# A change to a kernel

A Trainium2 kernel in raw Bass. Each change is traced through the code before it is run; then its result is given, and at the end why.

## The inputs

From the reference program:

~~~python
D_MODEL = 1024
BATCH = 1
SEQ = 512
DEPTH = 2
CHUNK = 64
NORM_EPS = 1e-6
FFN_HALF = 0.5
D_FF = 2816
A_HEAD_DIM = 64
A_WIDTH = D_MODEL // 2
A_HEADS = A_WIDTH // A_HEAD_DIM
W_LORA = 64
A_LORA = 64
G_LORA = 128
GN_EPS = 64e-5
A_PROJ = 3 * A_WIDTH + W_LORA + A_LORA + G_LORA
A_SPLITS = (A_WIDTH, 2 * A_WIDTH, 3 * A_WIDTH, 3 * A_WIDTH + W_LORA,
            3 * A_WIDTH + W_LORA + A_LORA)
B_WIDTH = D_MODEL // 2
B_BLOCKS = 8
B_BLOCK_DIM = B_WIDTH // B_BLOCKS
CONV_WIDTH = 4
LRU_C = 8.0
IN_PROJ = A_PROJ + 2 * B_WIDTH
C_HEAD_DIM = 64
C_HEADS = D_MODEL // C_HEAD_DIM
C_WIDTH = C_HEADS * C_HEAD_DIM
Q_BLOCK = 128
HEAD_DIM = 64
A_GROUPS = 4
A_WIDTH_2 = A_GROUPS * HEAD_DIM
A_CHUNK = 128
B_HEADS = 4
B_WIDTH_2 = B_HEADS * HEAD_DIM
RET_CHUNK = 128
ROPE_BASE = 10000.0
C_HEADS_2 = 8
C_KV_HEADS = 2
C_WIDTH_2 = C_HEADS_2 * HEAD_DIM
C_KV_WIDTH = C_KV_HEADS * HEAD_DIM
CMP_BLOCK = 32
CMP_STRIDE = 16
SEL_BLOCK = 64
N_SEL = 8
WINDOW = 512
CONV_WIDTH_2 = 3
def setup_inputs(seed=0):
    out = dict(first_inputs(seed))
    for name, value in second_inputs(seed + 1).items():
        if name != "x":
            out[name + "_2"] = value
    return out
def setup_inputs(seed=0):
    import zlib
    import numpy as np
    out = dict(_drawn_inputs(seed))
    spreads = {}
    factors = {'l0_k_k': 3.532, 'l0_gate_a_b': 8.0, 'l0_gate_x_b': 8.0}
    for name, (base, spread) in spreads.items():
        noise = np.random.default_rng([zlib.crc32(name.encode()), seed]).standard_normal(out[name].shape)
        drawn = base * np.exp(spread * noise) if base else spread * noise
        out[name] = __import__('jax').numpy.asarray(drawn.astype(out[name].dtype))
    for name, factor in factors.items():
        out[name] = (out[name] * factor).astype(out[name].dtype)
    return out
~~~

## The kernel

This version passes the check below. Parts that the changes do not touch are left out, as marked.

~~~python
import numpy as np
import concourse.bass as bass
from concourse import mybir
from contextlib import ExitStack
F32 = mybir.dt.float32
F32R = mybir.dt.float32r
ALU = mybir.AluOpType
ACT = mybir.ActivationFunctionType
AX = mybir.AxisListType.X
T = 512
D = 1024
DFF = 2816
# ... lines 13 to 46 left out
def constants():
# ... lines 48 to 56 left out
    c["first"] = (i32 // 2 == j32 // 2) & (i32 % 2 < 1) & (j32 % 2 >= 1)
# ... lines 58 to 94 left out
FFN1, MIX0, FFN2, FFN3, MIX1, FFN4, HYB0, CONV0, HYB1, CONV1 = range(10)
# ... lines 96 to 108 left out
class Waits:
    def __init__(self, engine, handles, table):
        self.engine, self.handles, self.table, self.passed = engine, handles, table, {}
    def wait_ge(self, *events):
        for event in events:
# ... lines 114 to 116 left out
            if self.passed.get(name, 0) < count:
                self.passed[name] = count
                self.engine.wait_ge(self.handles[name], count)
class Ring:
# ... lines 121 to 123 left out
    def plan(self, name, *ended, hold=False, group=None):
        group = group or self.all
        at = self.at.get(group, 0)
        while group[at % len(group)] in self.held:
            at += 1
        i = group[at % len(group)]
        self.at[group] = at + 1
        self.where[name], self.former[name], self.ended[i] = i, self.ended[i], ended
        if hold:
            self.held.add(i)
    def release(self, name):
        self.held.discard(self.where[name])
    def __getitem__(self, name):
        return self.buffers[self.where[name]]
    def before(self, *name):
        return self.former[name]
MIX0_TILES = [12, 4, 5, 6, 7, 0, 1, 2, 3, 8, 9, 10, 11, 13, 14, 15, 16, 17, 18, 19, 20, 21]
# ... lines 141 to 147 stand in the diff
LRU_CHUNK_AT = {(0, 4): [(2, 1)], (0, 5): [(2, 2)], (0, 6): [(2, 3)], (1, 0): [(3, 1)], (1, 1): [(3, 2)],
                (1, 2): [(3, 3)], (1, 4): [(2, 4), (3, 4)]}
INVERSE_AT = {at: n for n, at in enumerate([(0, 4), (0, 5), (0, 6)] + [(1, i) for i in range(7)]
                                         + [(2, i) for i in range(4)])}
STEPS_INV, STEPS_CHUNK, STEPS_NORM = 14, 7, 5
def recurrence_steps():
    for c in range(4):
        for i in range(4 if c == 0 else 0, STEPS_CHUNK):
            if (c, i) in INVERSE_AT:
                yield "inverse", 1, INVERSE_AT[c, i]
            yield "chunk", c, i
            if c and 0 < i <= STEPS_NORM:
                yield "norm", c - 1, i - 1
            for j, part in LRU_CHUNK_AT.get((c, i), ()):
                yield "lru", j, part
    for i in range(STEPS_NORM):
        yield "norm", 3, i
def out_order(kt, early):
    if not early:
        for m in range(8):
            for k in range(kt):
                yield m, k, k == 0, k == kt - 1
        return
    rest = [k for k in range(kt) if k not in early]
    for ks in (early, rest):
        for m in range(4):
            for k in ks:
                yield m, k, k == early[0], k == rest[-1]
    for m in range(4, 8):
        for k in range(kt):
            yield m, k, k == 0, k == kt - 1
EARLY_OUT = {1: [4, 5, 6, 7], 4: [0, 1, 2, 3, 4, 5, 6], 6: [0, 1, 2, 3, 4, 5, 6], 8: [0, 1, 2, 3, 4, 5, 6]}
GAINS = {FFN1: "l0_ffn1_pre_g", MIX0: "l0_mix_pre_g", FFN2: "l0_ffn2_pre_g", FFN3: "l1_ffn1_pre_g",
         MIX1: "l1_mix_pre_g", FFN4: "l1_ffn2_pre_g"}
LN_NEXT = {HYB0: ("ln1_g_20", "ln1_b_20", 0, 3), CONV0: ("ln2_g_20", "ln2_b_20", 1, 0),
           HYB1: ("ln1_g_21", "ln1_b_21", 1, 3)}
# ... lines 184 to 200 left out
def build(nc, a, order, known):
    ctx = ExitStack()
    with ctx:
# ... lines 204 to 258 left out
        def hp(k, lo=0, hi=T):
# ... lines 260 to 294 left out
        def u8(x, rows=slice(0, 128), first=0, n=32):
            return x[rows].rearrange("p (u x) -> p u x", u=8)[:, :, first:first + n]
# ... lines 297 to 327 left out
        def ahead_of(s, i):
            return BASE[s] + max(8, i + AHEAD)
        boot_halves = [0, 0, 1, 2, 2, 3, 4, 5]
        def ahead_of_out(s, m):
            if s in EARLY_OUT:
# ... lines 333 to 336 left out
        def mixed(k):
            return (ah(4 + k), ah(k)) if k < 4 else hp(k)
        def ah_free(s):
            return [] if s == 0 else [("x", s, 7)] if s - 1 in (MIX0, MIX1, HYB0, HYB1) else [("out", s - 1, 7)]
        def rs_free(s):
            return [("ysc", s - 1, 6), ("ysc", s - 1, 7)] if s else []
        def hyb_done(s):
            return [("nsl", s, 3)]
        ps = Ring([b for b in banks])
        scr = Ring([SCR[:, i * T:(i + 1) * T] for i in range(5)])
        def plan_chunk(c):
            if c % 16 == 14 and c < 2 * N_ADA:
                ps.plan(("adamm", c // 16), ("mod", c // 16))
        def plan_first(s, name, ended, n=6):
            for i in range(n):
                ps.plan((name, s, i), ended(i))
            for c in range(n):
# ... lines 354 to 362 stand in the diff
                if n % 8 == 0:
                    plan_chunk(first_chunk + n // 8)
        def plan_next(s):
            for k in range(8):
                if s in (FFN1, MIX0, FFN2, FFN3, MIX1, FFN4):
                    if k:
                        scr.plan(("xq", s, k), ("xacc", s, k))
                elif s < 10:
                    scr.plan(("hx", s, k), ("hl", s, k))
        def plan_postnorm(s, first_chunk, kt):
            for m in range(8):
                if m:
                    scr.plan(("yq", s, m), ("yacc", s, m) if m < 7 else ("ysum", s))
            plan_out(s, first_chunk, kt, lambda m: ("y", s, m))
            ps.plan(("ysum0", s), ("yln0", s))
            ps.plan(("ysum", s), ("yln", s))
# ... lines 379 to 391 left out
        def plan_mix0():
# ... lines 393 to 395 left out
            def prep(j, q):
# ... lines 397 to 399 left out
                elif q == 1:
                    ps.plan(("kqmm", j), ("kqmax", j))
                    scr.plan(("cw", j), ("aacw", j), ("kcw", j), group=(3,))
                elif q == 2:
                    scr.plan(("ex", j), ("rex", j), group=(4,))
            plan_first(s, "proj", ended)
            ps.plan(("xsum", s), ("xln", s))
            for i in range(22):
# ... lines 408 to 410 left out
                if i < 14:
                    scr.plan(("pc0", i), ("pw0", i), group=(0, 1))
                if i in BONUS_SUMS_AT:
                    ps.plan(("bonmm", BONUS_SUMS_AT[i]), ("bon", BONUS_SUMS_AT[i]))
                for j, q in PREP_AT.get(i, ()):
                    prep(j, q)
            def lru(j, part):
# ... lines 418 to 420 left out
                elif part == 2:
                    scr.plan(("gq", j), ("gm2", j), group=(4,))
# ... lines 423 to 452 left out
            def norm(c, i):
                if i == 0:
                    ps.plan(("fmean", c), ("fy", c))
                elif i == 1:
                    scr.plan(("fq", c), ("fn", c), group=(4,))
# ... lines 458 to 460 left out
            for i in range(4):
                scr.plan(("inv", i), ("dd", 2 + i % 2, 5 + i // 2), group=(i,))
            for i in range(STEPS_INV):
                inverse(0, i)
                for j, part in LRU_AT.get(i, ()):
# ... lines 466 to 481 left out
        def plan_mix1():
# ... lines 483 to 491 left out
            def scores(n):
                for h in range(2):
                    ps.plan(("z", n, h), ("att", n, h), group=zs)
            scores(0)
            for half, group in ((0, (2, 3, 4, 5)), (1, (6, 7, 2, 3))):
                for c in range(4):
                    ps.plan(("vp", s, half, c), ("v", half, c), group=group)
            scores(1)
            for n in range(24):
                if n < 22:
                    scores(n + 2)
                if n % 3 == 1:
                    ps.plan(("ob", n // 3), ("al1", n // 3), group=outs)
            plan_postnorm(s, BASE[s] + 24, 8)
        def plan_ln(s, first_chunk, kt):
            plan_out(s, first_chunk, kt, lambda m: ("y0", s, m))
# ... lines 508 to 524 left out
        SCORES, BY_KEYS, OUTS = (0, 1, 2, 3), (4, 5, 6), (7,)
        def plan_hyb(s):
            def tokens(grp):
                for c in range(4):
                    if grp == 0:
                        ps.plan(("vp", s, grp, c), ("vb", s, c))
                    else:
                        ps.plan(("vp", s, grp, c), ("vs", s, c), group=BY_KEYS + OUTS)
            def pieces(at):
                for what, *x in HYB_PIECES.get(at, ()):
# ... lines 535 to 547 left out
                                ps.plan(("vcp", s, g), ("vc", s, g))
                    elif what == "rs":
                        for h in (2 * x[0], 2 * x[0] + 1):
                            ps.plan(("rs", s, h, x[1]), ("rd", s, h, x[1]))
                            scr.plan(("rdq", s, h, x[1]), ("rv", s, x[0], x[1]))
                    elif what == "rv":
                        if x[1] == 0:
                            ps.plan(("ret", s, x[0]), ("rety", s, x[0]), hold=True)
                    elif what == "rety":
                        ps.release(("ret", s, x[0]))
                    elif what == "gmean":
                        ps.plan(("gmean", s, x[0]), ("gy", s, x[0]))
                        scr.plan(("gq", s, x[0]), ("gnm", s, x[0]))
                    elif what == "gvar":
                        ps.plan(("gvar", s, x[0]), ("gln", s, x[0]))
                    elif what == "sgp":
# ... lines 564 to 570 stand in the diff
            for i in range(6, 15):
                ps.plan(("proj", s, i), ("pj", s, HYB_TILES[i]))
                pieces(i)
            def scores(m, part):
                for g in range(2):
                    ps.plan(("qk", s, m, part, g), ("e", s, m, part, g), group=SCORES)
            scores(0, 0)
            scores(0, 1)
            tokens(1)
            scores(0, 2)
            ps.plan(("proj", s, 15), ("pj", s, HYB_TILES[15]), group=OUTS)
# ... lines 582 to 587 stand in the diff
                        scores(m + 1, (i + 1) // 2)
                if m % 2:
                    for g in range(2):
                        ps.plan(("ptc", s, m // 2, g), ("ptcc", s, m // 2, g), group=BY_KEYS)
                else:
                    ps.plan(("so", s, m // 2), ("nsl", s, m // 2), group=OUTS)
            plan_ln(s, BASE[s] + 24, 8)
        for k in range(1, 8):
            scr.plan(("xq", FFN1, k), ("xacc", FFN1, k))
        for s in range(a["last"] + 1):
            if s in NAMES:
                plan_ffn(s)
            elif s == MIX0:
                plan_mix0()
            elif s == MIX1:
                plan_mix1()
            elif s in (HYB0, HYB1):
# ... lines 605 to 607 left out
        def tensor_program(e):
# ... lines 609 to 636 left out
            def project_first(s, wname, cols):
                for k in range(8):
                    hh, hl = hp(k)
                    halves = []
                    if k == 0 and s:
                        w.wait_ge(("hh0", s))
                        for i in range(6):
                            w.wait_ge(*ps.before("proj", s, i))
                            wh, wl, used = blocks(wname, k * 128, cols[i])
# ... lines 646 to 654 left out
                    else:
                        w.wait_ge(("hh", s, k))
                        for i in range(6):
                            if k == 0:
                                w.wait_ge(*ps.before("proj", s, i))
                            wh, wl, used = blocks(wname, k * 128, cols[i])
# ... lines 661 to 668 left out
            def project(s, i, wname, c0):
                w.wait_ge(*ps.before("proj", s, i))
                for k in range(8):
                    wmm(ps["proj", s, i][:], (wname, k * 128, c0), hp(k), k == 0, k == 7,
                        *([("proj", s, i)] if k == 7 else []))
            def project_tokens(s, grp, n, wname, c0):
                for k in range(8):
                    wh, wl, used = blocks(wname, k * 128, c0, 4)
                    for c in range(4):
                        if k == 0:
                            w.wait_ge(*ps.before("vp", s, grp, c))
                        hh, hl = hp(k, 128 * c, 128 * c + 128)
                        o = ps["vp", s, grp, c][:, 0:n]
                        e.matmul(o, hh, wh[:, 0:n], start=k == 0, stop=False)
                        e.matmul(o, hh, wl[:, 0:n], start=False, stop=False)
                        mm = e.matmul(o, hl, wh[:, 0:n], start=False, stop=k == 7)
                        done = ([("vp", s, grp, c)] if k == 7 else []) + (used if c == 3 else [])
                        if done:
                            mm.then_inc(pe_done.did(*done))
            def sum_of_squares(s):
                w.wait_ge(("xacc", s, 7), ("boot_pool",), ("cst",), *ps.before("xsum", s))
                e.matmul(ps["xsum", s][:], MEANM, ACC[:], start=True, stop=True).then_inc(pe_done.did(("xsum", s)))
            def halves_of_out(s, kt, half, k, wh, wl, used, hi, lo):
                cs = HALVES[half]
                o = (ps["out", s, 7] if half else ps["out70", s])[:, cs]
                e.matmul(o, wh, hi[:, cs], start=k == 0, stop=False)
                e.matmul(o, wh, lo[:, cs], start=False, stop=False)
                mm = e.matmul(o, wl, hi[:, cs], start=False, stop=k == kt - 1)
# ... lines 697 to 705 stand in the diff
                        w.wait_ge(ready(k))
                        tail.append((k, *blocks(wname, k * 128, m * 128), *pairs(k)))
                        if k < kt - TAIL:
                            halves_of_out(s, kt, 0, *tail[k])
                            halves_of_out(s, kt, 1, *tail[k])
                        continue
                    if first:
                        w.wait_ge(*ps.before("out", s, m))
                    w.wait_ge(ready(k))
                    wmm(ps["out", s, m][:], (wname, k * 128, m * 128), pairs(k), first, last,
                        *([("out", s, m)] if last else []))
                    if last and m == 4 and s >= HYB0:
# ... lines 718 to 723 stand in the diff
                    if half == 0 and s in ROOT_MEAN_SQUARE:
                        w.wait_ge(("yacc", s, 6), *ps.before("ysum0", s), *ps.before("ysum", s))
                        e.matmul(ps["ysum0", s][:, HALVES[0]], MEANM, ACC[:, HALVES[0]], start=True, stop=False)
                        e.matmul(ps["ysum", s][:, HALVES[1]], MEANM, ACC[:, HALVES[1]], start=True, stop=False)
                if s not in ROOT_MEAN_SQUARE:
                    return
                for half, cs in enumerate(HALVES):
                    w.wait_ge(("ysq", s, 7) if half else ("ysq70", s))
                    e.matmul((ps["ysum", s] if half else ps["ysum0", s])[:, cs], MEANM, scr["yq", s, 7][:, cs], start=False,
                             stop=True).then_inc(pe_done.did(("ysum", s) if half else ("ysum0", s)))
            def mean_and_squares(s):
                y7, q7 = out_of(s)[:, 7 * T:8 * T], scr["yq", s, 7]
                sums, squares = [ps["ysum0", s], ps["ysum", s]], [ps["yvar0", s], ps["yvar", s]]
                w.wait_ge(("ysqs", s, 6), *ps.before("yvar0", s), *ps.before("yvar", s))
                for half, cs in enumerate(HALVES):
# ... lines 739 to 750 left out
            def ffn(s):
# ... lines 752 to 757 left out
                project_out(s, n + "_w_out", NF, halves_ah, lambda k: ("al", s, k))
            def conv(s):
# ... lines 760 to 764 left out
                project_out(s, f"w_down_2{l}", NF, halves_ah, lambda k: ("al", s, k))
                mean_and_squares(s)
            def mix0(s):
# ... lines 768 to 783 left out
                for i in range(6, 22):
                    project(s, i, "l0_w_in", cols[i])
                    if i in BONUS_SUMS_AT:
                        j = BONUS_SUMS_AT[i]
# ... lines 788 to 790 left out
                    for j, q in PREP_AT.get(i, ()):
# ... lines 792 to 968 left out
                for i in range(STEPS_INV):
                    inverse(0, i)
                    for j, part in LRU_AT.get(i, ()):
# ... lines 972 to 990 left out
                project_out(s, "l0_w_out", 8, mixed, lambda k: ("ylo", 3) if k < 4 else ("ml", k))
            def mix1(s):
# ... lines 993 to 1061 left out
                project_out(s, "l1_w_out", 8, lambda k: (ah(k), ah(8 + k)), lambda k: ("al1", k))
            def hyb(s):
                l = (s - HYB0) // 2
# ... lines 1065 to 1068 left out
                def pieces(at):
                    for what, *x in HYB_PIECES.get(at, ()):
# ... lines 1071 to 1198 left out
                        w.wait_ge(("cpm", s, g), *ps.before("ptc", s, r, g))
                        for qt in range(4):
                            o = 128 * r + 32 * qt
                            mm = e.transpose(ps["ptc", s, r, g][0:32, 128 * qt:128 * qt + 128], H["PC"][g][:, o:o + 32],
                                             IDENT)
                        mm.then_inc(pe_done.did(("ptc", s, r, g)))
                def compressed_values(r):
                    w.wait_ge(("ptcc", s, r, 0), ("ptcc", s, r, 1), ("vc", s, 1))
                    for g in range(2):
                        p0 = 64 * g
                        mm = e.matmul(ps["so", s, r][p0:p0 + 64, :], H["VC"][:, p0:p0 + 64], H["PTC"][g][0:31, :],
                                      start=False, stop=True, skip_group_check=True)
                    mm.then_inc(pe_done.did(("cval", s, r)))
                scores(0, 0)
                scores(0, 1)
# ... lines 1214 to 1222 stand in the diff
                            scores(1, 0)
                        if i in (1, 3) and m < 7:
                            scores(m + 1, (i + 1) // 2)
                    if m % 2:
                        compressed_by_keys(m // 2)
# ... lines 1228 to 1235 stand in the diff
                stages[s](s)
        def scalar_program(e):
            w = Waits(e, handles, known)
            halved = [0]
            def halve_to(c):
                while halved[0] <= min(c, a["chunks"] - 1):
                    n = halved[0]
                    w.wait_ge(("raw", item_of(n)), *([("used", n - NSPL)] if n >= NSPL else []))
                    q, r = n % NSPL * 1024, item_of(n) % NRAW * 1024
                    e.activation(SPH[:, q:q + 1024], RAW[:, r:r + 1024], ACT.Copy).then_inc(hi_ready.did(("hi", n)))
                    halved[0] += 1
            def ln_exp_table():
                e.preload_act_table_set("natural_log_exp_and_others")
            def rsqrt_of(src, out, eps, scale, first, second, load=True):
                if load:
                    ln_exp_table()
                e.activation(out, src, ACT.Ln, bias=eps, scale=scale).then_inc(act_done.did(first))
                w.wait_ge(first)
# ... lines 1254 to 1257 left out
            def squares_of_out(s):
                for m in range(8):
                    halve_to(ahead_of_out(s, m))
# ... lines 1261 to 1281 left out
            def next_tile(s, k, free):
                if s > a["last"]:
                    return
                hi, lo = hp(k)
                if k == 0 and s:
                    w.wait_ge(free)
                    for half, cs in enumerate(HALVES):
# ... lines 1289 to 1292 left out
                        else:
                            if out_of(s - 1) is Yh and s > HYB0:
# ... lines 1295 to 1311 left out
            def x_of_norm(s, k, half, cs):
                gname, bname = (f"ln{1 + s % 2}_{g}_2{(s - HYB0) // 2}" for g in "gb")
# ... lines 1314 to 1318 left out
            def next_tiles(s):
                for k in range(8):
                    next_tile(s, k, ("out", s - 1, 7))
                    if k % 2:
                        halve_to(BASE[s] + 3 + k // 2)
            def ffn(s):
                if s == 0:
                    halve_to(BASE[s] + 6)
                rsqrt_of_x(s, *rs_free(s))
                for m in range(NF):
                    halve_to(ahead_of(s, 2 * m + 1))
# ... lines 1330 to 1336 left out
            def mix0(s):
# ... lines 1338 to 1386 left out
                for i in range(22):
                    halve_to(ahead_of(s, min(i, 17)))
# ... lines 1389 to 1399 left out
                    for j, q in PREP_AT.get(i, ()):
# ... lines 1401 to 1404 left out
                def lru(j, part):
# ... lines 1406 to 1433 left out
                    else:
                        w.wait_ge(("yb", 3 if j == 2 else j), ("proj", s, 21))
                        e.activation(hp(4 + j)[0], wk(GB[j]), ACT.Copy).then_inc(act_done.did(("mh", 4 + j)))
# ... lines 1437 to 1490 left out
                for i in range(STEPS_INV):
                    inverse(0, i)
                    for j, part in LRU_AT.get(i, ()):
# ... lines 1494 to 1496 left out
                    if i in HALVED_AT:
                        halve_to(ahead_of(s, HALVED_AT[i]))
# ... lines 1499 to 1514 left out
            def mix1(s):
                rsqrt_of_x(s, *rs_free(s))
                rcol = SCRX[:, 0:4]
                for i in range(6, 16):
                    halve_to(ahead_of(s, i - 4))
# ... lines 1520 to 1526 left out
                halve_to(ahead_of(s, 15))
# ... lines 1528 to 1548 left out
                for half in range(2):
                    halve_to(BASE[s] + 16 + 4 * half + 2 + AHEAD)
# ... lines 1551 to 1554 left out
                halve_to(BASE[s] + 23 + AHEAD)
# ... lines 1556 to 1566 left out
            def scaled_out(s, l, o, *free):
                Y = out_of(s)
# ... lines 1569 to 1572 left out
                for m in range(8):
                    if m < 7:
                        halve_to(ahead_of_out(s, m))
                    if m == 6:
                        ln_exp_table()
                    if m == 7:
                        for half, cs in enumerate(HALVES):
                            b = ps["out", s, 7] if half else ps["out70", s]
                            w.wait_ge(("out", s, 7) if half else ("out70", s))
                            e.activation(Y[:, 7 * T:8 * T][:, cs], b[:, cs], ACT.Copy, scale=modc(l, o, 7)).then_inc(
                                act_done.did(("y0", s, 7) if half else ("y070", s)))
# ... lines 1584 to 1589 left out
                    e.activation(Y[:, m * T:(m + 1) * T], ps["out", s, m][:], ACT.Copy, scale=modc(l, o, m)).then_inc(
                        act_done.did(("y0", s, m)))
# ... lines 1592 to 1596 left out
            def layer_norm(s):
                Y = out_of(s)
# ... lines 1599 to 1606 left out
                for k in range(8):
                    if Y is Ya:
                        next_tile(s + 1, k, ("out", s, 7))
                    if k or Y is Ya or s == a["last"]:
# ... lines 1611 to 1613 left out
                    if k == 0:
                        halve_to(ahead_of_out(s, 7))
                    if k % 2 and s < a["last"]:
                        halve_to(BASE[s + 1] + 3 + k // 2)
            def conv(s):
                l = (s - CONV0) // 2
                cwn, cbn = f"conv_w_2{l}", f"conv_b_2{l}"
                for m in range(NF):
                    halve_to(ahead_of(s, 2 * m + 1))
# ... lines 1623 to 1634 left out
            def hyb(s):
                l = (s - HYB0) // 2
# ... lines 1637 to 1644 left out
                def pieces(at):
                    for what, *x in HYB_PIECES.get(at, ()):
# ... lines 1647 to 1681 left out
                for i in range(6):
                    halve_to(ahead_of(s, i))
                    tile(i)
                halve_to(BASE[s] + 9 + AHEAD)
# ... lines 1686 to 1690 left out
                for i in range(6, 15):
                    halve_to(BASE[s] + i + 4 + AHEAD)
# ... lines 1693 to 1724 left out
                halve_to(BASE[s] + 21 + AHEAD)
# ... lines 1726 to 1730 left out
                for m in range(8):
# ... lines 1732 to 1739 left out
                    if m == 0:
                        halve_to(BASE[s] + 23 + AHEAD)
                    if 1 <= m <= 4:
                        k = m - 1
                        w.wait_ge(("vp", s, 1, 3), ("sgo", s, k) if k < 2 else ("gnl0", s, k - 2))
                        e.activation(hp(k)[0], wk((U + QB)[k]), ACT.Copy).then_inc(act_done.did(("out_hi", s, k)))
                    if m % 2:
                        r = m // 2
                        w.wait_ge(("cval", s, r))
                        e.activation(hp(4 + r)[0], ps["so", s, r][:], ACT.Copy).then_inc(act_done.did(("nsh", s, r)))
# ... lines 1750 to 1754 left out
            for k in range(8):
                next_tile(FFN1, k, ("boot_pool",))
                halve_to(boot_halves[k])
            w.wait_ge(("cst",))
            stages = [ffn, mix0, ffn, ffn, mix1, ffn, hyb, conv, hyb, conv]
            for s in range(a["last"] + 1):
                stages[s](s)
        def vector_program(e):
# ... lines 1763 to 1784 left out
            def halve_to(c):
                while halved[0] <= min(c, a["chunks"] - 1):
                    n = halved[0]
                    if n % 2 == 0 and 0 < n <= 2 * N_ADA:
                        ada(n // 2 - 1)
                    if n == 2 * N_ADA + 2:
                        mods(N_ADA // 8 - 1)
                    w.wait_ge(("hi", n))
                    q, r = n % NSPL * 1024, item_of(n) % NRAW * 1024
                    e.tensor_tensor(SPL[:, q:q + 1024], RAW[:, r:r + 1024], SPH[:, q:q + 1024].bitcast(F32),
                                    ALU.subtract).then_inc(lo_ready.did(("lo", n)))
                    halved[0] += 1
            def add_square(s, k):
                if s <= a["last"] and s in GAINS and k:
                    w.wait_ge(("xsq", s, k), *([("xacc", s, k - 1)] if k > 1 else []))
                    e.tensor_tensor(ACC[:], ACC[:], scr["xq", s, k], ALU.add).then_inc(dve_done.did(("xacc", s, k)))
            def next_tile(s, k, after_hx=None):
                if s > a["last"]:
                    return
                hi, lo = hp(k)
# ... lines 1805 to 1808 left out
                else:
                    t = scr["hx", s, k]
                    if s == HYB0 and k:
                        w.wait_ge(("x", s, k), ("mods",), *scr.before("hx", s, k))
                        x, g, b = xt(k), modc(0, 1, k), modc(0, 0, k)
                    elif k:
                        at = 16 * (s - 1 - HYB0)
                        w.wait_ge(("ysc", s - 1, k), ("mods",), *scr.before("hx", s, k))
                        x = (Yh if s == HYB1 else Ya)[:, k * T:(k + 1) * T]
# ... lines 1818 to 1824 left out
            def copies_of_out(s, *free):
                Y = out_of(s)
                for m in range(8):
                    halve_to(ahead_of_out(s, m))
# ... lines 1829 to 1840 left out
            def postnorm(s, gname):
                Y = out_of(s)
# ... lines 1843 to 1846 left out
                for half, cs in enumerate(HALVES):
# ... lines 1848 to 1853 left out
                    if s + 1 == HYB0 and s < a["last"]:
                        w.wait_ge(("x", s + 1, 0) if half else ("x0", s + 1), ("mods",), *scr.before("hx", s + 1, 0))
                        e.tensor_scalar(scr["hx", s + 1, 0][:, cs], x, modc(0, 1, 0), modc(0, 0, 0), ALU.mult,
                                        ALU.add).then_inc(dve_done.did(("hx", s + 1, 0) if half else ("hx0", s + 1)))
                scale(1)
                for k in range(8):
                    if k:
                        w.wait_ge(("ysc", s, k))
                        e.scalar_tensor_tensor(xt(k), Y[:, k * T:(k + 1) * T], pc(gname, k), xt(k), ALU.mult,
                                               ALU.add).then_inc(dve_done.did(("x", s + 1, k)))
                    if 0 < k < 7:
                        scale(k + 1)
                    if k:
                        add_square(s + 1, k - 1)
                    next_tile(s + 1, k)
                    if k % 2 and s < a["last"]:
                        halve_to(BASE[s + 1] + 3 + k // 2)
# ... lines 1871 to 1877 stand in the diff
                        dve_done.did(("gate", s, m)))
# ... lines 1879 to 1884 stand in the diff
                    e.tensor_tensor(al(m), g, ah(m).bitcast(F32), ALU.subtract).then_inc(dve_done.did(("al", s, m)))
                copies_of_out(s, ("proj", s, 2 * NF - 1))
                postnorm(s, NAMES[s] + "_post_g")
            def mix0(s):
                om = SCRX
                s1, s2 = om[:, 16:20], om[:, 20:24]
                lam = pc("l0_lambda", 0, 4)
                R, K, V, LO, GLO = [0, 1, 2, 3], [4, 5, 6, 7], [8, 9, 10, 11], 12, 13
                AA, KK, BON = [14, 15, 16, 17], [18, 19, 20, 21], [22, 23, 24, 25]
                XB, GB = [30, 31, 32, 33], [34, 35, 36, 37]
                LW, RM = rwkv["LW"], rwkv["RM"]
                MID, DD, DM, DE = rwkv["MID"], rwkv["DD"], rwkv["DM"], rwkv["DE"]
                e.tensor_scalar(om[:, 0:14], pc("l0_mu", 0, 14), -1.0, 1.0, ALU.mult, ALU.add).then_inc(
                    dve_done.did(("om",)))
                e.tensor_scalar(om[:, 28:32], pc("l0_k_a", 0, 4), 0.5, None, ALU.mult)
                e.tensor_scalar(om[:, 24:28], pc("l0_k_a", 0, 4), -0.5, 1.0, ALU.mult, ALU.add).then_inc(
# ... lines 1901 to 1916 left out
                def prep(j, q):
# ... lines 1918 to 1939 left out
                        w.wait_ge(("kmul", j))
                        e.tensor_tensor(wk(K[j]), wk(K[j]), kq, ALU.mult).then_inc(dve_done.did(("k1", j)))
                        w.wait_ge(("k1", j), ("pw0", 5 + j))
                        e.scalar_tensor_tensor(kq, wk(R[j]), pc("l0_r_k", j), wk(K[j]), ALU.mult, ALU.mult).then_inc(
                            dve_done.did(("rk_", j)))
                        e.scalar_tensor_tensor(wk(AA[j]), wk(AA[j]), 1.0, wk(KK[j]), ALU.add, ALU.mult).then_inc(
                            dve_done.did(("aa2", j)))
                    else:
                        w.wait_ge(("lwe", j), ("kk1", j), ("aa2", j))
                        e.scalar_tensor_tensor(wk(KK[j]), wk(KK[j]), -1.0, LW[j], ALU.mult, ALU.mult).then_inc(
                            dve_done.did(("kk2", j)))
                        w.wait_ge(("ex", j), ("rk_", j))
                        e.tensor_tensor(wk(R[j]), wk(R[j]), scr["ex", j], ALU.mult).then_inc(
                            dve_done.did(("rex", j)))
                        w.wait_ge(("enx", j))
                        e.tensor_tensor(wk(K[j]), wk(K[j]), cw, ALU.mult).then_inc(dve_done.did(("kcw", j)))
# ... lines 1956 to 1962 stand in the diff
                        e.tensor_tensor(scr["pc0", i], ps["proj", s, i][:], RS[:], ALU.mult).then_inc(
                            dve_done.did(("pe0", i)))
                    else:
                        e.tensor_tensor(wk((XB + GB)[i - 14]), ps["proj", s, i][:], RS[:], ALU.mult).then_inc(
                            dve_done.did(("pe0", i)))
                    if 1 <= i <= 14:
                        mix(i - 1)
                    if i == 5:
                        w.wait_ge(("lam_ln",), ("lam_max",))
                        e.tensor_tensor(s1, s1, s2, ALU.add).then_inc(dve_done.did(("lam_sp",)))
                        w.wait_ge(("lam_sp",))
                        e.tensor_scalar(s1, s1, -4.0, None, ALU.mult).then_inc(dve_done.did(("lam4",)))
                        w.wait_ge(("lam4",))
                        e.tensor_scalar(s2, s1, -1.0, None, ALU.mult).then_inc(dve_done.did(("lam8",)))
                    elif i == 15:
                        w.wait_ge(("glo_t",))
                        e.tensor_scalar(wk(GLO), wk(GLO), 1.0, 0.5, ALU.add, ALU.mult).then_inc(dve_done.did(("glo",)))
                    if i in BONUS_AT:
                        bonus(BONUS_AT[i])
                    for j, q in PREP_AT.get(i, ()):
# ... lines 1983 to 1985 left out
                def lru(j, part):
# ... lines 1987 to 2013 left out
                    else:
                        hi, lo = hp(4 + j)
# ... lines 2016 to 2018 left out
                S, MX, LV = rwkv["S"], rwkv["MX"], rwkv["LV"]
                Sv = S.rearrange("p (j v) -> p j v", j=4)
                strict, incl = LV[:, 0:128], LV[:, 128:256]
                first, diag = LV[:, 256:288], LV[:, 448:480]
# ... lines 2023 to 2026 left out
                def inverse(p, i):
# ... lines 2028 to 2034 left out
                    elif i == 1:
                        W2 = SCR[:, 0:2 * T].rearrange("p (c k f i x) -> p c k f i x", c=2, k=2, f=2, i=4)
                        for hf in range(2):
                            b = ps["ld", p, hf]
                            w.wait_ge(("ld", p), *([("dd", 0, 5), ("dd", 1, 5)] if p else []))
                            for o, k, mask in ((0, 1, first), (256, 0, LV[:, 288:320])):
# ... lines 2041 to 2118 left out
                for i in range(STEPS_INV):
                    inverse(0, i)
                    for j, part in LRU_AT.get(i, ()):
                        lru(j, part)
                    if i in FIRST_CHUNK_AT:
                        chunk(0, FIRST_CHUNK_AT[i])
                    if i in HALVED_AT:
                        halve_to(ahead_of(s, HALVED_AT[i]))
                for what, c, i in recurrence_steps():
                    if what == "inverse":
                        inverse(c, i)
                    elif what == "chunk":
                        chunk(c, i)
                    elif what == "lru":
                        lru(c, i)
                    else:
                        norm(c, i)
                copies_of_out(s)
# ... lines 2137 to 2143 stand in the diff
                SP = stick["SP"]
                def part(n, h):
                    o = AT_SP[n % 3]
                    return SP[n // 3 % 2][h][:, o:o + WIDTH[n % 3]]
                def low(n):
                    w.wait_ge(("z", n))
                    for h in range(2):
                        w.wait_ge(*([("sum", n - 4 - n % 3, h)] if n >= 6 else ah_free(s)))
                        e.tensor_scalar(part(n, h), ps["z", n, h][:, 0:WIDTH[n % 3]], 40.0, None, ALU.min).then_inc(
                            dve_done.did(("min", n, h)))
                def high(n):
                    for h in range(2):
                        w.wait_ge(("ln", n, h))
                        e.tensor_tensor(part(n, h), ps["z", n, h][:, 0:WIDTH[n % 3]], part(n, h), ALU.max).then_inc(
                            dve_done.did(("sp", n, h)))
                def out_lo(m):
# ... lines 2160 to 2164 left out
                halve_to(BASE[s] + 23 + AHEAD)
                low(1)
                for n in range(24):
# ... lines 2168 to 2171 left out
                    if n > 1 and n % 3 == 1:
                        out_lo(n // 3 - 1)
                out_lo(7)
                copies_of_out(s)
                postnorm(s, "l1_mix_post_g")
            def residual_out(s):
                Y = out_of(s)
# ... lines 2179 to 2190 left out
                for m in range(8):
                    halve_to(ahead_of_out(s, min(m, 6)))
                    y = Y[:, m * T:(m + 1) * T]
                    if m == 7:
                        for half, cs in enumerate(HALVES):
                            w.wait_ge(("y0", s, 7) if half else ("y070", s))
# ... lines 2197 to 2203 left out
                    w.wait_ge(("y0", s, m))
# ... lines 2205 to 2222 left out
            def layer_norm(s):
                Y = out_of(s)
# ... lines 2225 to 2243 left out
                for half, cs in enumerate(HALVES):
                    y0 = Y[:, 0:T]
                    w.wait_ge(("ysum", s) if half else ("ysum0", s), ("d2", s) if half else ("d20", s), ("ysq", s, 0),
                              ("yacc0", s))
                    less_mean(y0, half, cs).then_inc(dve_done.did(("yz0", s, half)))
                    w.wait_ge(("yrs", s) if half else ("yrs0", s), ("yz0", s, half))
                    e.tensor_tensor(y0[:, cs], y0[:, cs], RS[:, cs], ALU.mult).then_inc(
                        dve_done.did(("ysc", s, 0) if half else ("ysc0", s)))
                    if s < a["last"]:
                        n, at = s + 1, 16 * (s - HYB0)
                        w.wait_ge(("ysc", s, 0) if half else ("ysc0", s), ("mods",), *scr.before("hx", n, 0))
                        e.tensor_scalar(scr["hx", n, 0][:, cs], y0[:, cs], LNM[:, at:at + 1], LNM[:, at + 8:at + 9],
                                        ALU.mult, ALU.add).then_inc(dve_done.did(("hx", n, 0) if half else ("hx0", n)))
                centre(1)
                for k in range(8):
                    if s == a["last"]:
# ... lines 2260 to 2266 left out
                    if 1 <= k <= 2:
                        halve_to(BASE[s + 1] + 1 + k)
                        continue
                    if k % 2:
                        halve_to(BASE[s + 1] + 3 + k // 2)
            def conv(s):
                l = (s - CONV0) // 2
                cwn = f"conv_w_2{l}"
                for m in range(NF):
                    halve_to(ahead_of(s, 2 * m + 1))
# ... lines 2277 to 2291 left out
            def hyb(s):
                l = (s - HYB0) // 2
# ... lines 2294 to 2317 left out
                def pieces(at):
                    for what, *x in HYB_PIECES.get(at, ()):
# ... lines 2320 to 2341 left out
                        elif what == "cs":
# ... lines 2343 to 2347 left out
                            e.tensor_tensor(P3, ps["cs", s, g][:].rearrange("p (r x) -> p r x", r=4), b4(H["CMPN"]),
                                            ALU.add).then_inc(dve_done.did(("cmask", s, g)))
                            w.wait_ge(("cmask", s, g))
# ... lines 2351 to 2418 left out
                for i in range(6):
                    halve_to(ahead_of(s, i))
                    tile(i)
                blocks("k", 12)
                halve_to(BASE[s] + 9 + AHEAD)
# ... lines 2424 to 2428 left out
                for i in range(6, 15):
                    halve_to(BASE[s] + i + 4 + AHEAD)
# ... lines 2431 to 2470 left out
                halve_to(BASE[s] + 21 + AHEAD)
# ... lines 2472 to 2479 left out
                for m in range(8):
# ... lines 2481 to 2490 left out
                    elif m == 1:
                        halve_to(BASE[s] + 23 + AHEAD)
# ... lines 2493 to 2500 left out
                    if 1 <= m <= 4:
                        k = m - 1
                        hi, lo = hp(k)
                        w.wait_ge(("out_hi", s, k), ("sgo", s, k) if k < 2 else ("gnl0", s, k - 2))
                        e.tensor_tensor(lo, wk((U + QB)[k]), hi.bitcast(F32), ALU.subtract).then_inc(
                            dve_done.did(("out_lo", s, k)))
                    if m % 2:
                        r = m // 2
                        hi, lo = hp(4 + r)
                        w.wait_ge(("nsh", s, r))
                        e.tensor_tensor(lo, ps["so", s, r][:], hi.bitcast(F32), ALU.subtract).then_inc(
                            dve_done.did(("nsl", s, r)))
                residual_out(s)
                layer_norm(s)
            def mods_ready():
# ... lines 2516 to 2520 left out
                for s, (g, b, l, o) in LN_NEXT.items():
                    at = 16 * (s - HYB0)
# ... lines 2523 to 2526 left out
                for s, (g, b, l, o) in LN_NEXT.items():
                    at = 16 * (s - HYB0) + 8
# ... lines 2529 to 2535 left out
            for k in range(8):
# ... lines 2537 to 2539 left out
                halve_to(boot_halves[k])
# ... lines 2541 to 2543 left out
            for s in range(a["last"] + 1):
# ... lines 2545 to 2548 left out
        def gpsimd_program(e):
# ... lines 2550 to 2573 left out
            for s, stage in ((MIX0, mix0), (HYB0, hyb), (HYB1, hyb)):
                if s <= a["last"]:
                    stage(s)
        def sync_program(e):
# ... lines 2578 to 2604 left out
            for s in range(a["last"] + 1):
                if s == MIX0:
# ... lines 2607 to 2610 left out
                    e.dma_start(rwkv["LV"], consts(["strict", "incl", "first"] + [f"join{i}" for i in range(5)] + ["diag"])).then_inc(
# ... lines 2612 to 2617 left out
                elif s in (HYB0, HYB1):
                    ahead(s)
                    H = hyb_places(s)
                    w.wait_ge(*ah_free(s), ("sufl",) if s == HYB0 else ("tables2", HYB0))
                    e.dma_start(WK[:, 23 * T:23 * T + NSM2], a["sm2"][(s - HYB0) // 2]).then_inc(
# ... lines 2623 to 2631 left out
            for k in range(8):
                w.wait_ge(("x", a["last"] + 1, k))
# ... lines 2634 to 2657 left out
def weight(inputs, name):
# ... lines 2659 to 2665 left out
    if name.startswith("w_out_2"):
        w = np.array(inputs["w_out_2"][int(name[-1])])
# ... lines 2668 to 2711 left out
def make(nc, order, known):
# ... lines 2713 to 2715 left out
    a = {
# ... lines 2717 to 2720 left out
        "out": dram("out_0", (128, 8 * T), "ExternalOutput"), "chunks": chunks, "last": LAST,
# ... lines 2722 to 2741 left out
~~~

## The check

Each version is built for the chip and then run in the instruction-level simulator with its race detector on. The run must end, and the outputs must be finite and agree with the reference within bounds. A version can fail by a data race, a semaphore race, a deadlock, NaN or inf, wrong values, a read of memory that it has not written, or a refusal by the build. The simulator fills memory that was never written with NaN and refuses most reads of bytes that still belong to an earlier tile.

## Change 1, to the kernel above

~~~diff
--- before.py
+++ after.py
@@ -141,7 +141,7 @@
 PREP_AT = {7: [(0, 0)], 9: [(0, 1)], 10: [(0, 2)], 11: [(0, 3), (1, 0)], 12: [(1, 1)], 13: [(1, 2)],
            14: [(1, 3), (2, 0)], 15: [(2, 1)], 16: [(2, 2)], 17: [(2, 3), (3, 0)], 18: [(3, 1)], 19: [(3, 2)],
            20: [(3, 3)]}
-BONUS_SUMS_AT, BONUS_AT = {12: 0, 15: 1, 18: 2, 21: 3}, {13: 0, 16: 1, 19: 2}
+BONUS_SUMS_AT, BONUS_AT = {12: 0, 15: 1, 19: 2, 21: 3}, {13: 0, 16: 1, 20: 2}
 LRU_AT = {0: [(0, 0), (1, 0)], 1: [(0, 1), (1, 1)], 2: [(0, 2), (1, 2)], 3: [(0, 3), (1, 3)],
           4: [(0, 4), (1, 4)], 6: [(2, 0)], 8: [(3, 0)]}
 FIRST_CHUNK_AT, HALVED_AT = {9: 0, 10: 1, 11: 2, 12: 3}, {4: 18, 5: 19, 7: 20, 13: 21}
@@ -354,9 +354,11 @@
                 plan_chunk(BASE[s] + c)
         def plan_out(s, first_chunk, kt, ended):
             for n, (m, k, first, last) in enumerate(out_order(kt, EARLY_OUT.get(s))):
-                if first:
+                if first and (m or s not in (HYB0, HYB1)):
                     if m == 7:
                         ps.plan(("out70", s), ended(m))
+                    elif m == 4 and s in (HYB0, HYB1):
+                        ps.release(("out", s, 0))
                     ps.plan(("out", s, m), ended(m))
                 if last and m == 4 and s >= HYB0:
                     ps.plan(("yhalf", s), ("yc", s, 7))
@@ -564,7 +566,7 @@
                         ps.plan(("sgp", s, x[0]), ("sgb", s, x[0]))
                         scr.plan(("sgo", s, x[0]), ("sgo", s, x[0]))
                     elif what == "cs":
-                        ps.plan(("cs", s, x[0]), ("cmask", s, x[0]))
+                        ps.plan(("cs", s, x[0]), ("cmask", s, x[0]), group=(6, 7))
             plan_first(s, "proj", lambda i: ("pj", s, HYB_TILES[i]))
             tokens(0)
             pieces("tokens0")
@@ -582,6 +584,8 @@
             for m in range(8):
                 if m < 7:
                     scores(m + 1, 0)
+                else:
+                    ps.plan(("out", s, 0), ("y0", s, 0), hold=True, group=SCORES)
                 for i in range(5):
                     ps.plan(("pt", s, m, i), ("ptk", s, m, i), group=BY_KEYS)
                     if i in (1, 3) and m < 7:
@@ -697,9 +701,9 @@
                 done = (used if half else []) + ([("out", s, 7) if half else ("out70", s)] if k == kt - 1 else [])
                 if done:
                     mm.then_inc(pe_done.did(*done))
-            def project_out(s, wname, kt, pairs, ready):
+            def project_out(s, wname, kt, pairs, ready, begin=0, end=None):
                 tail = []
-                for m, k, first, last in out_order(kt, EARLY_OUT.get(s)):
+                for m, k, first, last in list(out_order(kt, EARLY_OUT.get(s)))[begin:end]:
                     if m == 7:
                         if k == 0:
                             w.wait_ge(*ps.before("out70", s), *ps.before("out", s, 7))
@@ -718,6 +722,8 @@
                         w.wait_ge(("yacc", s, 3), *ps.before("yhalf", s))
                         e.matmul(ps["yhalf", s][:], MEANM, ACC[:], start=True, stop=True).then_inc(
                             pe_done.did(("yhalf", s)))
+                if end:
+                    return
                 for half, cs in enumerate(HALVES):
                     for piece in tail[kt - TAIL:]:
                         halves_of_out(s, kt, half, *piece)
@@ -1214,9 +1220,12 @@
                 project_tokens(s, 1, 280, wn, 2560)
                 scores(0, 2)
                 project(s, 15, wn, cols[15])
+                ready = [("out_lo", s, k) for k in range(4)] + [("nsl", s, r) for r in range(4)]
                 for m in range(8):
                     if 0 < m < 7:
                         scores(m + 1, 0)
+                    elif m == 7:
+                        project_out(s, f"w_out_2{l}", 8, hp, lambda k: ready[k], end=4)
                     for i in range(5):
                         by_keys(m, i)
                         if i == 1 and m == 0:
@@ -1228,8 +1237,7 @@
                     values(m)
                     if m % 2:
                         compressed_values(m // 2)
-                ready = [("out_lo", s, k) for k in range(4)] + [("nsl", s, r) for r in range(4)]
-                project_out(s, f"w_out_2{l}", 8, hp, lambda k: ready[k])
+                project_out(s, f"w_out_2{l}", 8, hp, lambda k: ready[k], begin=4)
                 mean_and_squares(s)
             stages = [ffn, mix0, ffn, ffn, mix1, ffn, hyb, conv, hyb, conv]
             for s in range(a["last"] + 1):
@@ -1871,7 +1879,8 @@
                 add_square(s + 1, 7)
             def ffn(s):
                 for m in range(NF):
-                    halve_to(ahead_of(s, 2 * m + 1))
+                    if m:
+                        halve_to(ahead_of(s, 2 * m + 1))
                     g, u = scr["g", s, m], scr["u", s, m]
                     w.wait_ge(("proj", s, 2 * m), ("rs", s), *scr.before("g", s, m))
                     e.tensor_tensor(g, ps["proj", s, 2 * m][:], RS[:], ALU.mult).then_inc(
@@ -1879,6 +1888,8 @@
                     w.wait_ge(("proj", s, 2 * m + 1), *scr.before("u", s, m))
                     e.tensor_tensor(u, ps["proj", s, 2 * m + 1][:], RS[:], ALU.mult).then_inc(
                         dve_done.did(("up", s, m)))
+                    if m == 0:
+                        halve_to(ahead_of(s, 1))
                     w.wait_ge(("silu", s, m), ("up", s, m))
                     e.tensor_tensor(g, g, u, ALU.mult).then_inc(dve_done.did(("prod", s, m)))
                     w.wait_ge(("ah", s, m))
@@ -1956,7 +1967,8 @@
                         e.scalar_tensor_tensor(wk(AA[j]), wk(AA[j]), 0.5, cw, ALU.mult, ALU.mult).then_inc(
                             dve_done.did(("aacw", j)))
                 for i in range(22):
-                    halve_to(ahead_of(s, min(i, 17)))
+                    if i:
+                        halve_to(ahead_of(s, min(i, 17)))
                     w.wait_ge(("proj", s, i), ("rs", s), *ah_free(s))
                     if i < 14:
                         w.wait_ge(*scr.before("pc0", i))
@@ -2137,7 +2149,8 @@
                 postnorm(s, "l0_mix_post_g")
             def mix1(s):
                 for i in range(16):
-                    halve_to(ahead_of(s, i))
+                    if i:
+                        halve_to(ahead_of(s, i))
                     w.wait_ge(("proj", s, i), ("rs", s), *ah_free(s))
                     e.scalar_tensor_tensor(wk(i), ps["proj", s, i][:], 0.125 if i < 8 else 1.0, RS[:], ALU.mult,
                                            ALU.mult).then_inc(dve_done.did(("qk", i)))
~~~

### Trace

1. Hunks in order.
- `BONUS_SUMS_AT`/`BONUS_AT`: the bonus sum of j=2 moves from i=18 to i=19 and its use from 19 to 20. Touches the ring entry `("bonmm", 2)` and the buffer its matmul reads.
- `plan_out`: for HYB stages, out 0 is no longer planned here, and its bank is released before out 4 is planned.
- `cs`: plan restricted to banks 6 and 7.
- `plan_hyb`: at m=7, `("out", s, 0)` is planned with hold in SCORES (banks 0 to 3).
- `project_out`: `begin`/`end` slice, with a return when `end` is set.
- `hyb` (tensor): the first four out steps move to the start of m=7, and the rest use `begin=4`.
- Vector `ffn`, `mix0`, `mix1`: the first `halve_to` comes after the first evacuation.

2. Out slice. `EARLY_OUT[6]` is [0..6], so `out_order(8, ...)` begins (0,0),(0,1),(0,2),(0,3),(0,4). `[0:4]` gives m=0, k=0..3, with `first` at k=0 and no `last`. `begin=4` resumes at (0,4) with first False, then (0,5),(0,6), then m=1. Every step is executed once and in the old order, so the weight stream order is unchanged unless the code between uses weights. The printed part of the m=7 pass uses none. k=0..3 wait on `("out_lo", s, k)`, which vector raises in its passes m=1..4, after `("out_hi", s, k)`. Neither needs tensor's pass 7. HYB blocks at 24 come from chunk BASE+24, and `halve_to(BASE[s] + 23 + AHEAD)` covers it in passes 0 and 1 when AHEAD is at least 1.

3. Bank of out 0. Scores plan 8 × 3 × 2 = 48 entries in SCORES. With nothing held there, entry 48 falls on bank 0, former entry 44, which is scores(7,1) g=0, ended by `("e", s, 7, 1, 0)`. Tensor waits for it through `if first: w.wait_ge(*ps.before("out", s, m))`. No later scores exist. by_keys and ptc use 4..6, and so uses 7. Outs 1..3 skip bank 0 through `while group[...] in self.held`. So the open accumulation is not cleared by another start matmul. The PSUM page of the Trainium skill says such a clear would lose the partial sum silently, and here the hold prevents it.

4. Release. `ps.release(("out", s, 0))` is reached at (4,0), after (0,7) has been emitted. If out 4 or a later one lands on bank 0, its former is `("y0", s, 0)`, which scalar raises on its read of out 0. For m=7 the first branch plans out70 as before. CONV stages take neither new path. This place closes.

5. `cs` in (6, 7). The new group counter starts at 0, so g=0 goes to 6 and g=1 to 7, unless a held `ret` bank shifts it. Former events still come from `self.ended[i]`, so overwriting is waited for. Could both 6 and 7 be held by `ret`? `HYB_PIECES` is left out, so this cannot be decided and no finding rests on it.

6. Moved `halve_to`. Can the first evacuation wait for chunks not yet halved? project_first uses 8 × 6 = 48 blocks, 6 chunks, BASE..BASE+5. Vector's postnorm ends with `halve_to(BASE[s + 1] + 3 + k // 2)` at k=7, which is BASE+6. At boot `boot_halves` ends at 5. Both cover BASE+5, so proj 0 and 1 can finish. In `ffn` the halving comes before the wait on `silu`, after gate and up, which need only proj, rs and scr slots. Closed by those two lines.

7. The bonus shift. Vector's prep of j writes, in the part printed: `e.scalar_tensor_tensor(kq, wk(R[j]), pc("l0_r_k", j), wk(K[j]), ...)` with `("rk_", j)`. So one buffer named `kq` first carries the normalisation factor (`wk(K[j]) * kq`) and afterwards the bonus product. The bonus sum `bonmm` j must read that product. For j=2, q=2 stands at i=16.

8. Which slot is `kq`? scr has five: `pc0` takes (0, 1), `cw` (3,), `ex` (4,). The q=0 plan, lines 397 to 399, is left out. The printed groups leave slot 2, the same for every j. The slot of j=3 can be refilled only when j=2's last reader, `bonmm` 2, is over.

9. Run the order for a normal trip, j=0 to 1. q=0 of j=1 is at i=11, so its write into kq waits for bonmm 0. Tensor issues bonmm 0 at i=12, and then in the same i=12, in the printed order, the prep (1,1), whose matmul `kqmm` 1 reads kq of j=1. In `plan_mix0` the line `if i in BONUS_SUMS_AT` precedes `for j, q in PREP_AT.get(i, ())`, and tensor has the same order. For j=1 to 2: bonmm 1 at 15, kqmm 2 at 15 after it. In the old code, bonmm 2 at 18 and kqmm 3 at 18 after it. Each sum stood at the last place before the next `kqmm`.

10. New order for j=2 to 3. `PREP_AT[17]` holds (3, 0) and `PREP_AT[18]` holds (3, 1). Tensor at i=18: project 18, no bonus sum, then `kqmm` 3, which waits for kq of j=3. That kq is filled in prep (3, 0), which must wait for the slot's former user, ended by bonmm 2. Bonmm 2 is now at i=19 on tensor, behind `kqmm` 3. Tensor's queue holds matmuls in program order, so bonmm 2 cannot pass. Tensor waits for the fill and the fill waits for tensor, a closed cycle.

11. Could it be otherwise? Were the slot's end declared as an event earlier than bonmm 2, kq would be overwritten while still needed, giving a race or wrong bonus instead. Only a second buffer for kq, in the left-out lines, would save it. The j=3 sum at 21 has no successor and is safe, and `BONUS_AT` 20 after the sum at 19 is itself ordered.

12. Weighing. The hyb out split and the moved halvings close on printed lines. The `cs` group stays open but benign where visible. The bonus sum now stands behind `kqmm` 3, whose input reuses the buffer that the sum must first free. With kq in a single slot, that cycle is met on every schedule, in MIX0, before any HYB stage. The forecast is a deadlock, with the unseen plan line of kq as the remaining doubt.

Verdict before the run: it deadlocks (chance of passing: 24 in 100).

### Result

The version passed the check.

## Why change 1 passed

A near version deadlocked:

~~~text
DeadlockException: Deadlock detected!
simulate(): machine quiescent with 55 timeline(s) still parked — deadlock:
  core 0 I-13527: parked on SemWait { wait: SyncWait { sync_type: semaphore, id: 101, ant_name: Some("s_scalar_done"), wait_mode: sem_ge_imm, wait_value: Some(820), wait_reg: None }, receive_overhead_ns: 29 }
  core 0 
~~~

From that version to this one:

~~~diff
--- before.py
+++ after.py
@@ -358,4 +358,6 @@
                     if m == 7:
                         ps.plan(("out70", s), ended(m))
+                    elif m == 4 and s in (HYB0, HYB1):
+                        ps.release(("out", s, 0))
                     ps.plan(("out", s, m), ended(m))
                 if last and m == 4 and s >= HYB0:
@@ -584,5 +586,5 @@
                     scores(m + 1, 0)
                 else:
-                    ps.plan(("out", s, 0), ("y0", s, 0), group=SCORES)
+                    ps.plan(("out", s, 0), ("y0", s, 0), hold=True, group=SCORES)
                 for i in range(5):
                     ps.plan(("pt", s, m, i), ("ptk", s, m, i), group=BY_KEYS)
~~~

The riskiest place is the accumulation of out 0. `project_out(s, f"w_out_2{l}", 8, hp, lambda k: ready[k], end=4)` opens it before the last attention pass. `EARLY_OUT` makes `out_order` issue k=0 to 6 for m=0, 1, 2 and 3 before any k=7, so outs 1 to 3 start while out 0 is unfinished.

Each start waits on the bank's former user. Out 0 ends with `("y0", s, 0)`, a scalar event that follows `("out", s, 0)`, which only the matmul (0,7) gives. If out 1, 2 or 3 took out 0's bank, tensor would wait for a scalar event that depends on a matmul later in tensor's own stream.

`hold=True` makes `while group[at % len(group)] in self.held` skip that bank. `ps.release(("out", s, 0))` comes at m=4, after (0,7) in the order, so a later out that takes the bank waits for an event that can arrive.

The near version differs only in this hold and release. It parks I-13527 on `s_scalar_done` at 820. That this is the wait for y0 is likely; the message names only the semaphore. The rule comes from the code's own `Ring` and from tensor's program order, which the Trainium skill's TensorE page states for matmuls.

On a chip. No chip run of this version is shown, and a pass in the simulator leaves that open.

The trace in hindsight. Step 10 went wrong, resting on step 8. Step 8 found by elimination that "The printed groups leave slot 2, the same for every j", and step 10 then said the fill "must wait for the slot's former user, ended by bonmm 2". Neither was checked. Step 7's claim that the sum "must read that product" and step 9's "its write into kq waits for bonmm 0" rest on the same left-out lines. Step 7 also calls the first content of `kq` a normalisation factor, while the printed wait before its use is on `("kmul", j)`, a multiplier of the key. No printed `scr.plan` names `bonmm` as an end: the only printed plan with it is `ps.plan(("bonmm", BONUS_SUMS_AT[i]), ("bon", BONUS_SUMS_AT[i]))`, a PSUM bank. Step 12 named the unseen plan line as a doubt and made "met on every schedule" depend on a single slot, but it still forecast the deadlock from it. Step 11's choice between a cycle, a race and a second buffer rests on the same guess. The pass shows that no such cycle exists; it does not show which buffer the sum reads.

Step 3 also misjudged what the hold prevents. A start on out 0's bank would first wait for `("y0", s, 0)`, so the printed result of dropping the hold is a deadlock, not the cleared partial sum that step 3 named. The count of 48 score entries per stage, entry 44 of the stage as the former user of out 0's bank when nothing is held, and the slice in step 2 hold on recount. Bank 0 itself is right only for HYB0, and only if no earlier plan used that group. `self.at` is not reset in the printed code, so HYB1 starts its scores one entry further on, after HYB0's 48 scores and its out 0, and its out 0 falls on bank 1. Step 5's "starts at 0" has the same gap, since the groups of the left-out lines are not shown.

To carry over. When an accumulation is opened early and finished later, check that no bank planned in between can be its own, since that start would wait on an event behind its own queue. A cycle needs a printed end event for every link; a slot found by elimination is only a doubt.
